# A change to a kernel

A Trainium2 kernel in Tile. Each change is traced through the code before it is run; then its result is given, and at the end why.

## The inputs

From the reference program:

~~~python
D_MODEL = 1024
BATCH = 1
SEQ = 512
DEPTH = 1
SSM_WIDTH = D_MODEL // 2
SSM_GROUP = 16
SSM_GROUPS = SSM_WIDTH // SSM_GROUP
SSM_STATE = 64
SSM_CHUNK_MAX = 512
DT_MIN = 1e-3
DT_MAX = 1e-1
ATTN_HEADS = 8
HEAD_DIM = 64
ATTN_WIDTH = ATTN_HEADS * HEAD_DIM
IDX_HEADS = 8
IDX_DIM = 64
IDX_SCALE = (IDX_HEADS * IDX_DIM) ** -0.5
TOPK_MAX = 256
Q_BLOCK = 128
RMS_EPS = 1e-6
IN_WIDTHS = (
    SSM_WIDTH,
    SSM_WIDTH,
    ATTN_WIDTH,
    HEAD_DIM,
    HEAD_DIM,
    ATTN_WIDTH,
    IDX_HEADS * IDX_DIM,
    IDX_DIM,
    IDX_HEADS,
    D_MODEL,
    D_MODEL,
)
IN_COLS = sum(IN_WIDTHS)
IN_SPLITS = tuple(int(s) for s in np.cumsum(IN_WIDTHS)[:-1])
N_HEADS = 16
HEAD_DIM_2 = D_MODEL // N_HEADS
D_ATTN = N_HEADS * HEAD_DIM_2
BLOCK_Q = 128
SB_SCALE = HEAD_DIM_2 ** -0.5
POOL_WINDOWS = (2, 4, 8, 16)
N_POOL_GROUPS = len(POOL_WINDOWS)
D_POOL = D_MODEL
POOL_GROUP_DIM = D_POOL // N_POOL_GROUPS
IN_COLS_2 = sum(SPLITS)
EPS = 1e-6
def setup_inputs(seed=0):
    out = dict(first_inputs(seed))
    for name, value in second_inputs(seed + 1).items():
        if name != "x":
            out[name + "_2"] = value
    return out
def setup_inputs(seed=0):
    import zlib
    import numpy as np
    out = dict(_drawn_inputs(seed))
    spreads = {}
    factors = {'norm_g': 8.0,
     'b_mod': 8.0,
     'a_re': 64.0,
     'a_im': 64.0,
     'b_re': 64.0,
     'b_im': 64.0,
     'c_re': 64.0,
     'c_im': 64.0,
     'log_dt': 64.0,
     'b_glu': 30.366,
     'final_g': 2.806,
     'norm_gain_2': 5.691,
     'b_ada_2': 8.0,
     'pool_scale_2': 5.416}
    for name, (base, spread) in spreads.items():
        noise = np.random.default_rng([zlib.crc32(name.encode()), seed]).standard_normal(out[name].shape)
        drawn = base * np.exp(spread * noise) if base else spread * noise
        out[name] = __import__('jax').numpy.asarray(drawn.astype(out[name].dtype))
    for name, factor in factors.items():
        out[name] = (out[name] * factor).astype(out[name].dtype)
    return out
~~~

## The kernel

This version passes the check below. Parts that the changes do not touch are left out, as marked.

~~~python
import math
from collections import deque
from contextlib import ExitStack
import numpy as np
import concourse.bacc as bacc
import concourse.bass as bass
import concourse.tile as tile
from concourse import mybir
from concourse._compat import with_exitstack
from concourse.bass_utils import run_bass_kernel_spmd
F32 = mybir.dt.float32
F32R = mybir.dt.float32r
BF = mybir.dt.bfloat16
I32 = mybir.dt.int32
AF = mybir.ActivationFunctionType
OP = mybir.AluOpType
PSUM = bass.MemoryType.PSUM
DRAM = bass.MemoryType.DRAM
D = 1024
S = 512
EPS = 1e-6
NEG = -1.0e30
MAGIC = 1.5 * 2.0 ** 23
TWO_PI = 2.0 * math.pi
# ... lines 25 to 27 left out
PI_MAX = float(np.nextafter(np.float32(math.pi), np.float32(0)))
LN2_HI = 0.693359375
LN2_LO = math.log(2.0) - 0.693359375
OFF = {0: 0, 1: 512, 3: 896, 2: 1024}
QOFF = {3: 0, 2: 512, 0: 896, 1: 1024}
LOGEXP = "natural_log_exp_and_others"
VECS = (("c", 0, 8), ("c_2", 8, 8), ("norm_g", 16, 8), ("b_mod", 24, 16), ("norm_gain_2", 40, 8),
        ("b_ada_2", 48, 16), ("b_glu", 64, 8), ("d_skip", 72, 4), ("pool_scale_2", 76, 8))
NVEC = 84
class Mod:
    def __init__(self, ws, w, a, c):
        self.ws, self.w, self.a, self.c, self.n, self.done = ws, w, a, c, 0, None
        self.items = []
    def add(self):
        i = len(self.items)
        self.items.append(self.ws.add([self.w[i * 256:(i + 1) * 256, self.a:self.a + D]], 2, [None],
                                      order=False)[0][0])
        self.ws.order.append(self)
    def step(self):
        ws, V = self.ws, self.ws.nc.vector
# ... lines 48 to 60 left out
    def finish(self):
        while self.n < 4:
            self.ws.step()
        return self.acc
class Weights:
    LIVE = 3
    def __init__(self, nc, raws, his, los, new_acc):
        self.nc, self.raws, self.his, self.los, self.new_acc = nc, raws, his, los, new_acc
        self.items, self.raw, self.parts, self.order, self.uses = [], {}, {}, [], {}
        self.left = []
        self.loaded = self.pos = self.live = self.used = 0
        self.own, self.pooled = {}, set()
    def add(self, srcs, K, cuts, uses=1, order=True, own=None):
        i = len(self.items)
        self.items.append((srcs, K, sum(x.shape[1] for x in srcs), cuts))
        self.left.append(len(cuts))
        ids = [(i, j) for j in range(len(cuts))]
        for p in ids:
            self.uses[p] = uses
            if own:
                self.own[p] = own
        if order:
            self.order += ids
        return ids
    def load(self, upto=10 ** 9):
        while self.loaded < min(upto, len(self.items)) and self.loaded - self.used < 2:
            i = self.loaded
            srcs, K, n, _ = self.items[i]
            t = self.raws.tile([128, 2048], F32, name="raw")[:, :K * n].rearrange("p (k n) -> p k n", k=K)
            o = 0
            for s in srcs:
                w = s.shape[1]
                self.last = self.nc.sync.dma_start(t[:, :, o:o + w], s.rearrange("(k p) n -> p k n", p=128)).ins
                o += w
            self.raw[i] = t
            self.loaded += 1
    def taken(self, i):
        self.left[i] -= 1
        if self.left[i] == 0:
            del self.raw[i]
            self.used += 1
        self.load()
    def split(self, p):
# ... lines 104 to 109 left out
        else:
            self.live += 1
            tiles = [pool.tile([128, 1024], F32R, name=nm)[:, :K * n].rearrange("p (k n) -> p k n", k=K)
# ... lines 113 to 119 left out
    def step(self):
        p = self.order[self.pos]
        self.pos += 1
        if isinstance(p, tuple):
            self.split(p)
        else:
            p.step()
    def ahead(self):
        self.load()
        mod = False
        while self.pos < len(self.order):
            p = self.order[self.pos]
            if isinstance(p, tuple):
                if p not in self.own and self.live >= self.LIVE or p[0] not in self.raw:
                    return
            elif mod or p.items[p.n] not in self.raw:
                return
            mod = mod or not isinstance(p, tuple)
            self.step()
    def get(self, p):
        while p not in self.parts:
            self.step()
        return self.parts[p]
    def done(self, p):
        self.uses[p] -= 1
        if self.uses[p] == 0 and p not in self.own:
            self.live -= 1
class Tables:
    SETS = {AF.Exp: LOGEXP, AF.Ln: LOGEXP, AF.Silu: "silu_and_others", AF.Sin: "silu_and_others",
            AF.Sigmoid: "sigmoid_and_others", AF.Gelu_apprx_tanh: "gelu_apprx_tanh_and_others"}
    def __init__(self, tc):
        self.tc, self.set, self.load, self.phase = tc, None, None, []
    def after(self, later, earlier):
        self.tc.add_manual_dep(later.ins, earlier.ins.name,
                               mybir.DependencyInfo(mybir.DependencyClass.NoSync, mybir.DependencyReason.DATA),
                               reason="activation tables")
    def __call__(self, out, x, func, **kw):
        s = self.SETS[func]
        if s != self.set:
            load = self.tc.nc.scalar.preload_act_table_set(s)
            for i in self.phase or ([self.load] if self.load else []):
                self.after(load, i)
            self.set, self.load, self.phase = s, load, []
        i = self.tc.nc.scalar.activation(out, x, func, **kw)
        self.after(i, self.load)
        self.phase.append(i)
class Rows:
    def __init__(self, tiles):
        self.t = tiles
    def __getitem__(self, i):
        return self.t[i // 4][:, i % 4]
@with_exitstack
def tile_two_hybrid_blocks(ctx: ExitStack, tc: tile.TileContext, A: dict, out: bass.AP):
    nc = tc.nc
    TAB = Tables(tc)
    V, ACT, G, PE = nc.vector, nc.scalar, nc.gpsimd, nc.tensor
    const = ctx.enter_context(tc.tile_pool(name="const", bufs=1))
    raws = ctx.enter_context(tc.tile_pool(name="raws", bufs=2))
    his = ctx.enter_context(tc.tile_pool(name="his", bufs=3))
    los = ctx.enter_context(tc.tile_pool(name="los", bufs=3))
    qp = ctx.enter_context(tc.tile_pool(name="qp", bufs=1))
    fp = ctx.enter_context(tc.tile_pool(name="fp", bufs=4))
    sm = ctx.enter_context(tc.tile_pool(name="sm", bufs=2))
    accp = ctx.enter_context(tc.tile_pool(name="accp", bufs=1))
    dr = ctx.enter_context(tc.tile_pool(name="dr", bufs=1, space=DRAM))
    pj = ctx.enter_context(tc.tile_pool(name="pj", bufs=2, space=PSUM))
    tp = ctx.enter_context(tc.tile_pool(name="tp", bufs=2, space=PSUM))
    aop = ctx.enter_context(tc.tile_pool(name="aop", bufs=1, space=PSUM))
    bigs = ctx.enter_context(ExitStack())
    mm = {}
    def banks(bufs, n):
        bigs.close()
        mm["big"] = bigs.enter_context(tc.tile_pool(name="big", bufs=bufs, space=PSUM, reuse_waits="tile"))
        mm["i"], mm["n"] = 0, n
    def tpt():
        mm["j"] = mm.get("j", 0) + 1
        if mm["j"] % 5 < 2:
            return tps()
        return mm["big"].tile([128, 512], F32, name="pb", tag="pb")
    def pjt(n=512):
        mm["i"] += 1
        if mm["i"] % mm["n"] < 2:
            return pj.tile([128, n], F32, name="pj")
        return mm["big"].tile([128, n], F32, name="pb", tag="pb")
    banks(1, 2)
    SHORT = (0, 1, 2, 5, 10, 11, 12, 15, 16, 17)
    phase = ctx.enter_context(ExitStack())
    cur = {}
    def new_phase():
        phase.close()
        cur["q"] = phase.enter_context(tc.tile_pool(name="qs", bufs=1, reuse_waits="tile"))
    new_phase()
    def Q(i, shape=None, dt=F32, **kw):
        t = (cur["q"] if i in SHORT else qp).tile([128, 2048], dt, name=f"q{i}", tag=f"q{i}")
        return t if shape is None else t.rearrange(shape, **kw)
    def Q4(i, dt=F32):
        return Q(i, "p (b f) -> p b f", dt, b=4)
    def Q2(i, dt=F32):
        return Q(i, "p (b f) -> p b f", dt, b=2)
    def f1(name="f1", dt=F32, n=S):
        return fp.tile([128, n], dt, name=name, tag="f1")
    def tps():
        return tp.tile([128, 512], F32, name="tps")
    def split(h, l, src):
        ACT.copy(h, src)
        V.tensor_sub(l, src, h.bitcast(F32))
    def bc(t, n):
        return t.unsqueeze(len(t.shape)).to_broadcast(list(t.shape) + [n])
    def run(g):
        for _ in g:
            pass
    X = [Q2(0), Q2(1)]
    for tb in range(4):
        nc.sync.dma_start(X[tb // 2][:, tb % 2], A["x"][0, tb * 128:(tb + 1) * 128])
    ident = const.tile([128, 128], F32)
    G.memset(ident, 0.0)
    G.affine_select(ident, ident, pattern=[[-1, 128]], base=0, channel_multiplier=1,
                    compare_op=OP.not_equal, fill=1.0)
    ones = const.tile([128, 128], F32)
    G.memset(ones, 1.0)
    trif = f1("trif", n=128)
    G.memset(trif, -1.0)
    G.affine_select(trif, trif, pattern=[[-1, 128]], base=0, channel_multiplier=1,
                    compare_op=OP.is_ge, fill=0.0)
    cidx = const.tile([128, 64], F32)
    G.iota(cidx, pattern=[[1, 64]], base=0, channel_multiplier=0, allow_small_or_imprecise_dtypes=True)
    adj = const.tile([128, 4, 16], F32, name="adj")
    G.iota(adj, pattern=[[0, 4], [1, 16]], base=1, channel_multiplier=0, allow_small_or_imprecise_dtypes=True)
    nones = const.tile([128, 128], F32R)
    V.tensor_scalar(nones, ones, -1.0, None, op0=OP.mult)
    ntri = const.tile([128, 128], F32R)
    V.tensor_copy(ntri, trif)
    hw = f1("hw", F32R)
    V.tensor_scalar(hw.rearrange("p (a b) -> p a b", a=4), ones.unsqueeze(1).to_broadcast([128, 4, 128]), 1.0, None, op0=OP.mult)
    scr = Q(5)
    vrs = {0: scr[:40, 1024:1152], 40: scr[:NVEC - 40, 1152:1280]}
    for name, o, n in VECS:
        src = A[name]
        while len(src.shape) > 1:
            src = src[0]
        a = o // 40 and 40
        (G if a else ACT).dma_start(vrs[a][o - a:o - a + n], src[:n * 128].rearrange("(a b) -> a b", b=128))
    wm = A["w_mod"][0].rearrange("(k p) n -> p k n", p=128)
    mods = [Q(i, "p (s k n) -> p s k n", s=2, k=8) for i in (3, 4, 7, 10, 11, 12, 17, 6)]
    def load_mod(f):
        for i in range(2):
            a = (1 - i) * D + f * 128
            nc.sync.dma_start(mods[f][:, i], wm[:, :, a:a + 128])
    load_mod(0)
    ws = Weights(nc, raws, his, los, lambda: accp.tile([128, D], F32, name="acc", tag="acc"))
    w_in, w_in2 = A["w_in"][0], A["w_in_2"][0]
    def cuts(K, widths):
        o, r = 0, []
        for w in widths:
            r.append((slice(0, K), slice(o, o + w)))
            o += w
        return r
    def units(w, a, n, mods=()):
        r = []
        for b in range(a, a + n, 256):
            r += ws.add([w[:, b:b + 256]], 8, cuts(8, (128, 128)))
            for m in mods:
                m.add()
        return r
    KH = [(slice(0, 4), slice(0, 256)), (slice(4, 8), slice(0, 256))]
    def pair(a, b):
        t = {}
        def get():
            if not t:
                t[0] = [Q(i, "p (k n) -> p k n", F32R, k=8) for i in (a, b)]
            return t[0]
        return get
    def tunits(w, a, own=None):
        return ws.add([w[:, a:a + 256]], 8, KH, uses=4, own=own)
    cs = const.tile([128, 16], F32)
    c1, c2 = cs[:, 0:8], cs[:, 8:16]
    W = {}
    W["kw"] = ws.add([w_in[:, 2688:2760], w_in[:, 1536:1664]], 8, cuts(8, (72, 128)))
    W["qi"] = ws.add([w_in[:, 2176:2432]], 8, cuts(8, (128, 128)), own=pair(8, 9))
    ws.pooled.update(W["kw"] + W["qi"])
    W["qi"] += units(w_in, 2432, 256)
# ... lines 301 to 303 left out
    W["shift2"] = Mod(ws, A["w_ada_2"][0], 0, c2)
    W["gate"] = Mod(ws, A["w_mod"][0], 2 * D, c1)
    modq = deque([W[n] for n in ("scale2", "shift2", "gate") for _ in range(4)])
    def spot(n):
        for _ in range(n):
            modq.popleft().add()
    for n, a, c in (("za", 512, (1, 1)), ("zb", 1664, (1, 1)), ("q", 1024, (0, 0)), ("gb", 3784, (0, 0, 0, 0))):
        W[n] = []
        for i, m in enumerate(c):
            W[n] += units(w_in, a + 256 * i, 256)
            spot(m)
    wg = A["w_glu"][0]
    W["glu"] = []
    for a in (0, 256):
        W["glu"] += ws.add([wg[:, a:a + 128], wg[:, 512 + a:640 + a], wg[:, a + 128:a + 256],
                            wg[:, 640 + a:768 + a]], 4, cuts(4, (256, 256)), uses=2)
    spot(4)
    W["ab"] = []
    for a in (0, 512):
        pb = ws.add([A["w_b_o"][0][:, a:a + 512]], 4, cuts(4, (256, 256)), uses=2, order=False)
        pa = ws.add([A["w_a_o"][0][:, a:a + 512]], 4, cuts(4, (256, 256)), uses=2, order=False)
        for x, y in zip(pa, pb):
            W["ab"].append((x, y))
            ws.order += [x, y] if len(W["ab"]) <= 0 else [y, x]
        spot(2)
    wo = A["w_out"][0]
    W["out"] = []
    for i in range(4):
        W["out"].append(tunits(wo, 256 * i, pair(8, 9) if i == 3 else None))
        spot((0, 0, 0, 0)[i])
    W["v2"] = [tunits(w_in2, 2 * D + 256 * i, pair(5, 12) if i == 0 else None) for i in range(4)]
    W["k2"], W["q2"], W["z2"] = [], [], []
    ZP = (1, 0, 0, 0, 1, 1, 1, 2, 2)
    for m in range(-1, 9):
        if m < 7:
            c = (m + 1) * 128
            k, q = ws.add([w_in2[:, D + c:D + c + 128], w_in2[:, c:c + 128]], 8, cuts(8, (128, 128)))
            W["k2"].append(k)
            W["q2"].append(q)
        for _ in range(ZP[m] if m >= 0 else 0):
            c = 3 * D + len(W["z2"]) * 128
            W["z2"] += ws.add([w_in2[:, c:c + 128]], 8, cuts(8, (128,)))
    ws.pooled.update(W["q2"][1::2])
    W["u"], W["zp"], W["pool"] = [], [], []
    for a in range(0, D, 256):
# ... lines 349 to 353 left out
    for a in range(0, D, 256):
        W["ma"] += units(w_in2, 6 * D + a, 256)
        if a < D - 256:
            W["ba"] += units(A["w_branch_a_2"][0], a, 256)
            W["mb"] += units(w_in2, 7 * D + a, 256)
        else:
            W["mb"] += units(w_in2, 7 * D + a, 256)
            W["ba"] += units(A["w_branch_a_2"][0], a, 256)
        W["bb"] += units(A["w_branch_b_2"][0], a, 256)
        W["gate2"].add()
    wo = A["w_out_2"][0]
    W["out2"] = [tunits(wo, 0), tunits(wo, 256), tunits(wo, 512), tunits(wo, 768, pair(10, 11))]
    load_mod(1)
    ws.load(1)
# ... lines 368 to 379 left out
    CW = scr[:, 1024:2048].rearrange("p (r j e n) -> p r j e n", r=2, j=4, e=2)
    vc = const.tile([128, NVEC], F32)
    warm = mm["big"].tile([128, 1536], F32, name="big")
    for i in range(12):
        PE.matmul(warm[:, :512], ntri, hw, start=True, stop=True)
    for a, b in ((0, 40), (40, NVEC)):
        tv = tps()
        PE.transpose(tv[:, :b - a], vrs[a][:b - a], ident[:b - a, :b - a])
        V.tensor_copy(vc[:, a:b], tv[:, :b - a])
        if a == 0:
            TAB(cs, vc[:, 0:16], AF.Silu)
    def modcols(m):
        acc = m.finish()
        ps = tps()
        for j in range(8):
            PE.matmul(ps[:, j:j + 1], acc[:, j * 128:(j + 1) * 128], ones[:, 0:1], start=True, stop=True)
        return ps[:, :8]
    def modscale(m, gain, bias, dst):
        V.tensor_add(dst, modcols(m), vc[:, bias + 8:bias + 16])
        V.scalar_tensor_tensor(dst, dst, 1.0, vc[:, gain:gain + 8], op0=OP.add, op1=OP.mult)
    def modshift(m, bias, dst):
        V.tensor_add(dst, modcols(m), vc[:, bias:bias + 8])
    def modgate(m, bias, gain, gf):
        g = gf[:, :D]
        G.dma_start(g, bias[2 * D:3 * D].rearrange("(a n) -> a n", a=1).to_broadcast([128, D]))
        G.dma_start(gf[:, D:], gain.rearrange("(a n) -> a n", a=1).to_broadcast([128, D]))
        acc = m.finish()
        for j in range(2):
            ps = tps()
            PE.matmul(ps, ones, acc[:, j * 512:(j + 1) * 512], start=True, stop=True)
            V.tensor_add(g[:, j * 512:(j + 1) * 512], ps, g[:, j * 512:(j + 1) * 512])
    def sumsq(x, ss):
        junk = f1("junk", BF, D)[:, :x.shape[1]]
        ACT.activation(junk, x, AF.Square, accum_out=ss)
    def rsqrt(v):
        n = v.shape[1]
        r0 = sm.tile([128, n], F32, name="r0", tag=f"r0{n}")
        TAB(r0, v, AF.Ln)
        TAB(r0, r0, AF.Exp, scale=-0.5)
        t = sm.tile([128, n], F32, name="rt", tag=f"rt{n}")
        V.tensor_mul(t, r0, r0)
        V.scalar_tensor_tensor(t, t, -0.5, v, op0=OP.mult, op1=OP.mult)
        V.scalar_tensor_tensor(r0, t, 1.5, r0, op0=OP.add, op1=OP.mult)
        return r0
    def exp_exact(dst, src):
        shp = list(src.shape)
        key = "x".join(str(z) for z in shp[1:])
        nm = sm.tile(shp, F32, name="ex_t", tag="ext" + key, bufs=1)
        kk = sm.tile(shp, F32, name="ex_k", tag="exk" + key, bufs=1)
        x = sm.tile(shp, F32, name="ex_x", tag="exx" + key, bufs=1)
        V.tensor_scalar(x, src, 88.0, -88.0, op0=OP.min, op1=OP.max)
        V.tensor_scalar(nm, x, 1.0 / math.log(2.0), MAGIC + 127.0, op0=OP.mult, op1=OP.add)
        V.tensor_scalar(kk, nm, MAGIC + 127.0, None, op0=OP.subtract)
        V.scalar_tensor_tensor(x, kk, -LN2_HI, x, op0=OP.mult, op1=OP.add)
        V.scalar_tensor_tensor(x, kk, -LN2_LO, x, op0=OP.mult, op1=OP.add)
# ... lines 435 to 437 left out
        V.tensor_scalar(nm.bitcast(I32), nm.bitcast(I32), 23, None, op0=OP.logical_shift_left)
        V.scalar_tensor_tensor(dst, kk, 1.0, nm, op0=OP.add, op1=OP.mult)
    def reduce_angle(r, th, k):
        V.tensor_scalar(k, th, 1.0 / TWO_PI, MAGIC, op0=OP.mult, op1=OP.add)
        V.tensor_scalar(k, k, MAGIC, None, op0=OP.subtract)
        V.scalar_tensor_tensor(r, k, -PI_C1, th, op0=OP.mult, op1=OP.add)
        V.scalar_tensor_tensor(r, k, -PI_C2, r, op0=OP.mult, op1=OP.add)
        V.scalar_tensor_tensor(r, k, -PI_C3, r, op0=OP.mult, op1=OP.add)
    def sincos(s, c, r, t):
        V.tensor_scalar(r, r, PI_MAX, -PI_MAX, op0=OP.min, op1=OP.max)
        TAB(s, r, AF.Sin)
        TAB(t, r, AF.Sin, scale=0.5)
        V.tensor_mul(t, t, t)
        V.tensor_scalar(c, t, -2.0, 1.0, op0=OP.mult, op1=OP.add)
    gs2 = const.tile([128, 8], F32)
    sh2 = const.tile([128, 8], F32)
    W["scale2"].done = lambda m: modscale(m, 40, 48, gs2)
    W["shift2"].done = lambda m: modshift(m, 48, sh2)
    T = {}
    A16 = dict(a=16, d=8)
    PADQ = "p (a d q) -> p a d q"
    def s5_params():
# ... lines 460 to 462 left out
        PR, PI, NR = (P1[:, 1536 + 128 * i:1664 + 128 * i].rearrange("p (m a) -> p m a", m=8) for i in range(3))
        ps = tps()
        V.tensor_copy(prow[:, 2].rearrange("a (b n) -> a b n", b=2), bc(ldt, 64))
        for r in range(3):
            PE.transpose(ps[:, r * 16:(r + 1) * 16], prow[:, r], ident[:16, :16])
        s5 = sm.tile([128, 3, 16], F32, name="s5", bufs=1)
        V.tensor_copy(s5, ps[:, :48].rearrange("p (a b) -> p a b", a=3))
        ar, ai = s5[:, 0], s5[:, 1]
        def st(nm, shp=(16,)):
            return sm.tile([128] + list(shp), F32, name=nm, bufs=1)
# ... lines 473 to 527 left out
    def s5_ba():
        bb, PR, PI = T["bb"], T["PR"], T["PI"]
        BA = [Q(11, PADQ, **A16), Q(12, PADQ, **A16)]
        tq = Q(6, PADQ, **A16)
        def outer(o, x, y):
            G.tensor_tensor(o[:, :, 1:], x.unsqueeze(2).to_broadcast([128, 16, 7, 16]),
                            bc(y[:, :7].rearrange("p m a -> p a m"), 16), op=OP.mult)
# ... lines 535 to 540 left out
    def s5_e():
# ... lines 542 to 546 left out
        E = Q(10, "p (r a c) -> p r a c", r=2, a=16)
        phi, phh, phl = th[:, 1], st("phh"), st("phl")
        V.tensor_scalar(phh, phi, 384.0, None, op0=OP.add)
        V.tensor_scalar(phh, phh, 384.0, None, op0=OP.subtract)
# ... lines 551 to 556 left out
        V.tensor_tensor(x0, bc(phh, 64), cb, op=OP.mult)
        V.tensor_scalar(x1, x0, 1.0 / TWO_PI, MAGIC, op0=OP.mult, op1=OP.add)
        V.tensor_scalar(x1, x1, MAGIC, None, op0=OP.subtract)
# ... lines 560 to 562 left out
        V.tensor_tensor(x2, bc(phl, 64), cb, op=OP.mult)
# ... lines 564 to 578 left out
    def s5_bat():
        BA = T["BA"]
        BAT = [Q(4, "p (a x) -> p a x", a=16), Q(5, "p (a x) -> p a x", a=16)]
        T["BAT"] = BAT
        for r in range(2):
            for q4 in range(4):
                ps = tps()
                for j in range(4):
                    a = q4 * 4 + j
                    PE.transpose(ps[:, j * 128:(j + 1) * 128], BA[r][:, a].rearrange("p d q -> p (d q)"), ident)
                ACT.copy(BAT[r][:, q4 * 4:(q4 + 1) * 4], ps.rearrange("p (a x) -> p a x", a=4))
                yield
    def s5_w():
        Cr, Ci, PR, PI, NR = T["Cr"], T["Ci"], T["PR"], T["PI"], T["NR"]
        WR, WI = Q(6, PADQ, **A16), Q(7, PADQ, **A16)
        tq = T["tqw"]
        G.tensor_scalar(NR, PR, -1.0, None, op0=OP.mult)
        def outer(o, x, y):
            G.tensor_tensor(o, x.unsqueeze(2).to_broadcast([128, 16, 8, 16]),
                            bc(y.rearrange("p m a -> p a m"), 16), op=OP.mult)
        outer(WR, Cr, PR)
        outer(tq, Ci, PI)
        G.tensor_tensor(WR, WR, tq, op=OP.subtract)
        outer(WI, Ci, NR)
        outer(tq, Cr, PI)
        G.tensor_tensor(WI, WI, tq, op=OP.subtract)
        T.update(WR=WR, WI=WI)
    def s5_scan(h):
        U, BAT, E, coef = T["U"], T["BAT"], T["E"], T["coef"]
        sv = [mm["big"].tile([128, 512], F32, name="pb", tag="pb").rearrange("p (a c) -> p a c", a=8)
# ... lines 609 to 620 left out
        SP, H = T["SP"], T["H"]
# ... lines 622 to 639 left out
    def s5_k():
        WR, WI, Cr, nCi, bd = T["WR"], T["WI"], T["Cr"], T["nCi"], T["bd"]
        ks = Q(11)[:32].rearrange("p (a x) -> p a x", a=16)
        ps = tps()
# ... lines 644 to 654 left out
        KF = [Q(8, "p (a x) -> p a x", a=16), Q(9, "p (a x) -> p a x", a=16)]
# ... lines 656 to 664 left out
    def s5_y():
        U, KF, WR, WI, H = T["U"], T["KF"], T["WR"], T["WI"], T["H"]
        Y = Q(10, "p (g c) -> p g c", g=32)
# ... lines 668 to 711 left out
    ss4 = sm.tile([128, 4], F32, name="ss4", bufs=1)
    for tb in range(4):
# ... lines 714 to 716 left out
    for tb in range(4):
# ... lines 718 to 722 left out
    gs = const.tile([128, 8], F32)
    sh = const.tile([128, 8], F32)
    hh, hl = Rows([Q4(13, F32R), Q4(14, F32R)]), Rows([Q4(15, F32R), Q4(16, F32R)])
    macc = Q(2, "p (f s n) -> p f s n", f=8, s=2)
    pmod = aop.tile([128, 512], F32, name="ao")
    for f in range(8):
        px = tps()
        for tb in range(4):
            PE.transpose(px[:, tb * 128:(tb + 1) * 128], X[tb // 2][:, tb % 2, f * 128:(f + 1) * 128], ident)
        pm = pmod[:, 2 * f:2 * f + 2]
        acc = macc[:, f]
# ... lines 734 to 748 left out
        G.tensor_tensor(hl[f], hf, hh[f].bitcast(F32), op=OP.subtract)
# ... lines 750 to 760 left out
    def unit(p, xh, xl, post, m0=0, M=128, ps=None, every=None):
        h, l = ws.get(p)
        K = h.shape[1]
        if ps is None:
            ps = pjt()
        for k in range(K):
            a, b = h[:, k, m0:m0 + M], l[:, k, m0:m0 + M]
            PE.matmul(ps[:M], a, xh[k], start=k == 0, stop=False)
            PE.matmul(ps[:M], a, xl[k], start=False, stop=False)
            PE.matmul(ps[:M], b, xh[k], start=False, stop=k == K - 1)
            if every or k == K // 2 - 1:
                yield
        ws.done(p)
        ws.ahead()
        post(ps)
        yield
    def unit_t(parts, tb, xh, xl, post):
        ps = pjt(256)
        t = slice(tb * 128, (tb + 1) * 128)
        for i, p in enumerate(parts):
            h, l = ws.get(p)
            for k in range(4):
                a, b = xh[4 * i + k][:, t], xl[4 * i + k][:, t]
                PE.matmul(ps, a, h[:, k], start=i == k == 0, stop=False)
                PE.matmul(ps, b, h[:, k], start=False, stop=False)
                PE.matmul(ps, a, l[:, k], start=False, stop=i == 1 and k == 3)
            ws.done(p)
        ws.ahead()
        post(ps)
        yield
    class Fill:
        def __init__(self):
            self.q = deque()
        def add(self, g):
            self.q.append(g)
        def half(self, n=1):
            while n > 0 and self.q:
                try:
                    next(self.q[0])
                    n -= 1
                except StopIteration:
                    self.q.popleft()
        def drain(self):
            while self.q:
                self.half()
    F = Fill()
    xd = dr.tile([512, 512], F32, name="xd")
    yd = dr.tile([512, 512], F32, name="yd")
    gad = dr.tile([1024, 512], F32, name="gad")
    gbd = dr.tile([1024, 512], F32, name="gbd")
    zad = dr.tile([1024, 512], F32, name="zad")
    x2d = dr.tile([512, 1024], F32, name="x2d")
    BK = Q(17)
    bias = BK[:, :1280]
    kD = BK[:, 1280:1792]
    kiH = const.tile([128, S], F32R, name="kiH")
    kiL = const.tile([128, S], F32R, name="kiL")
    wiT = const.tile([128, 4, 8], F32, name="wiT")
    vT = const.tile([128, 4, 64], F32, name="vT")
    qi = [Q4(4, F32R), Q4(9, F32R)]
    HALF = (slice(0, 64), slice(64, 128))
    def post_kiwi(ps):
        t = f1("kw")
        V.tensor_copy(t[:72], ps[:72])
        for e, p in enumerate(HALF):
            V.tensor_copy(kiH[p], t[:64])
            G.tensor_tensor(kiL[p], t[:64], kiH[HALF[0]].bitcast(F32), op=OP.subtract)
        p2 = tps()
        for tb in range(4):
            PE.transpose(p2[:, tb * 72:(tb + 1) * 72], t[:72, tb * 128:(tb + 1) * 128], ident[:72, :72])
        V.tensor_copy(wiT, p2[:, :288].rearrange("p (t x) -> p t x", t=4)[:, :, 64:])
    def post_kv(ps):
        t = f1("kv")
        V.tensor_copy(t, ps)
        G.dma_start(kD[0:64], t[0:64])
        G.dma_start(kD[64:128], t[0:64])
        p2 = tps()
        for tb in range(4):
            PE.transpose(p2[:, tb * 128:(tb + 1) * 128], t[:, tb * 128:(tb + 1) * 128], ident)
        V.tensor_copy(vT, p2.rearrange("p (t x) -> p t x", t=4)[:, :, 64:])
    def pairs(q, i, s=1.0):
        def post(ps):
            for e, p in enumerate(HALF):
                h, l = q[e][p], q[e][HALF[1 - e]]
                if i is not None:
                    h, l = h[:, i], l[:, i]
                ACT.mul(h, ps[p], s)
                V.scalar_tensor_tensor(l, ps[p], s, h.bitcast(F32), op0=OP.mult, op1=OP.subtract)
        return post
    def spill(d, i):
        def post(ps):
            t = f1("sp")
            ACT.copy(t, ps)
            ACT.dma_start(d[i * 128:(i + 1) * 128], t)
        return post
    def post_xa(i):
        def post(ps):
            t = f1("xa")
            ACT.copy(t.rearrange("p (j c) -> p j c", j=8), ps.rearrange("p (c j) -> p j c", j=8))
            ACT.dma_start(xd[i * 128:(i + 1) * 128], t)
        return post
    def scores(qb):
        N = 128 * (qb + 1)
# ... lines 864 to 881 left out
        G.affine_select(dg, dg, pattern=[[-1, 128]], base=0, channel_multiplier=1,
                        compare_op=OP.is_ge, fill=-1.0e38)
    def topk(qb):
        N = 128 * (qb + 1)
        o = QOFF[qb]
        s = bias[:, o:o + N]
        for r in range(16):
            m8 = sm.tile([128, 8], F32, name="m8")
            V.max(m8, s)
            V.match_replace(s, m8, s, -3.0e38)
            if r % 2:
                yield
        V.tensor_scalar(s, s, -2.0e38, NEG, op0=OP.is_gt, op1=OP.mult)
    b3 = mm["big"].tile([128, 1536], F32, name="big")
    b4 = [b3[:, i * 512:(i + 1) * 512] for i in range(3)]
    def post_qi(ps):
        pairs(qi, 0)(b4[0])
        pairs(qi, 1)(ps)
    side = [unit(p, hh, hl, post, M=M, ps=ps, every=1) for p, post, M, ps in
            ((W["kw"][0], post_kiwi, 72, None), (W["kw"][1], post_kv, 128, None),
             (W["qi"][0], lambda ps: None, 128, b4[0]), (W["qi"][1], post_qi, 128, b4[1]),
             (W["qi"][2], pairs(qi, 2), 128, b4[2]))]
# ... lines 904 to 909 left out
    G.affine_select(b0, b0, pattern=[[-1, 128]], base=0, channel_multiplier=1,
                    compare_op=OP.is_ge, fill=NEG)
    def chainit(*gs):
        for g in gs:
            yield from g
    def weave(n, *strands):
        for i in range(n):
            F.half()
            for g, first, every, steps in strands:
                if i >= first and (i - first) % every == 0:
                    for _ in range(steps):
                        next(g, None)
    def hp(g, off=None):
        while True:
            with tc.high_priority(off):
                try:
                    next(g)
                except StopIteration:
                    return
            yield
    def once(f):
        f()
        yield
# ... lines 933 to 940 left out
    U = Q(3, "p (g c) -> p g c", g=32)
# ... lines 942 to 958 left out
    za, zb = Q4(5), Q4(1)
    def silu(dst):
        return lambda ps: TAB(dst, ps, AF.Silu)
# ... lines 962 to 975 left out
    def heads():
        PT = [None, None]
# ... lines 978 to 982 left out
        def logits(h):
            p = HALF[h % 2]
            z = mm["big"].tile([128, 1536], F32, name="big")
# ... lines 986 to 989 left out
            L = Q(6 if h % 2 else 11)[:, :1280]
            mx = sm.tile([128, 4], F32, name="mx")
# ... lines 992 to 994 left out
            nm = sm.tile([128, 4], F32, name="nm")
            V.tensor_scalar(nm, mx, -0.125, None, op0=OP.mult)
            den = sm.tile([128, 4], F32, name="dn")
# ... lines 998 to 1001 left out
        def norm(h):
            L, den = state[h]
            rc = sm.tile([128, 4], F32, name="rc")
            V.reciprocal(rc, den)
            for qb, o, N in blocks:
                V.tensor_scalar(L[:, o:o + N], L[:, o:o + N], rc[:, qb:qb + 1], None, op0=OP.mult)
        def tr(h):
            L, _ = state.pop(h)
            pt = Q((9, 7, 8, 4)[h % 4])
            PT[h % 2] = pt
            for kbs, o, n in (((0,), 0, 512), ((1, 3), 512, 512), ((2,), 1024, 256)):
# ... lines 1013 to 1017 left out
                if kbs == (0,):
                    ACT.copy(pt[:, o:o + n], ps[:, :n])
                else:
                    V.tensor_copy(pt[:, o:o + n], ps[:, :n])
        def av(h):
            ao = aop.tile([128, 512], F32, name="ao")
            for kb in range(4):
                for e in range(2):
                    PE.matmul(ao[e * 64:(e + 1) * 64, kb * 128:], vT[:, kb],
                              PT[e][:, OFF[kb]:OFF[kb] + 512 - 128 * kb], start=kb == 0, stop=kb == 3)
            V.tensor_mul(zb[:, h // 2], ao, zb[:, h // 2])
        for h in range(9):
            if h < 8:
# ... lines 1031 to 1040 left out
    for i in range(8):
        F.half()
        if i % 2:
            next(hg)
    for i in range(8):
        F.add(unit(W["gb"][i], hh, hl, spill(gbd, i)))
    gg = None
    for i in range(16):
        F.half()
        if i % 2 or i > 10:
            next(hg, None)
        if i == 4:
            gg = s5_gelu()
            next(gg)
        elif i in (6, 8):
            next(gg)
        elif i == 10:
            run(gg)
# ... lines 1059 to 1061 left out
    def glu_b(i):
        def post(ps):
            t = ysg[i] = f1("sg")
            TAB(t, ps, AF.Sigmoid, bias=vc[:, 68 + i:69 + i])
        return post
    def glu_a(i):
        def post(ps):
            t = ysg.pop(i)
            V.scalar_tensor_tensor(t, ps, vc[:, 64 + i:65 + i], t, op0=OP.add, op1=OP.mult)
            V.tensor_mul(t, t, za[:, i])
            split(ph[:, i], pl[:, i], t)
        return post
    for i in range(4):
        p = W["glu"][i]
        F.add(unit(p, yh, yl, glu_b(i), 128))
        F.add(unit(p, yh, yl, glu_a(i), 0))
    for i in range(16):
        F.half()
        if i % 2:
            next(hg, None)
    run(hg)
    bh, bl = Q4(14, F32R), Q4(4, F32R)
    for i in range(4):
        split(bh[:, i], bl[:, i], zb[:, i])
    GA, GB = Rows([Q4(8), Q4(9)]), Rows([Q4(6), Q4(7)])
    for t, d in ((GA, gad), (GB, gbd)):
        for j in range(2):
            G.dma_start(t.t[j], d[j * 512:(j + 1) * 512].rearrange("(b p) f -> p b f", p=128))
    X = [Q2(2), Q2(1)]
    for tb in range(4):
        G.dma_start(X[tb // 2][:, tb % 2], A["x"][0, tb * 128:(tb + 1) * 128])
    ph, pl, bh, bl = Rows([ph]), Rows([pl]), Rows([bh]), Rows([bl])
    mh, ml = Rows([Q4(15, F32R), Q4(16, F32R)]), Rows([Q4(10, F32R), Q4(11, F32R)])
    banks(3, 5)
    def post_ab(t, i, last):
        def post(ps):
            TAB(t[i], t[i], AF.Sigmoid)
            V.tensor_mul(t[i], ps, t[i])
            if last:
                V.tensor_add(GA[i], GA[i], GB[i])
                split(mh[i], ml[i], GA[i])
        return post
    for j in range(4):
        pa, pb = W["ab"][j]
        side = [(pa, ph, pl, GA), (pb, bh, bl, GB)]
        if j >= 0:
            side.reverse()
        for n in (0, 1, 2, 3):
            k, i = n // 2, 2 * j + n % 2
            p, xh, xl, t = side[k]
            F.add(unit(p, xh, xl, post_ab(t, i, k == 1), i % 2 * 128))
    for i in range(32):
        F.half()
        if i == 4:
            GF = Q(17)
            modgate(W["gate"], A["b_mod"][0], A["final_g"], GF)
    def residual(c, tb, scale=lambda tb: 1.0):
        def post(ps):
            s = slice(c * 256, (c + 1) * 256)
            t = f1("rs", n=256)
            V.tensor_mul(t, ps, GF[:, s])
            x = X[tb // 2][:, tb % 2, s]
            V.scalar_tensor_tensor(x, x, scale(tb), t, op0=OP.mult, op1=OP.add)
        return post
    H2h, H2l = Rows([Q4(13, F32R), Q4(14, F32R)]), Rows([Q4(3, F32R), Q4(4, F32R)])
    XG = Q2(0)
    A_B = (slice(0, 768), slice(768, D))
    def normed(x, xg, gain):
        ss = sm.tile([128, 2, 2], F32, name="ss", tag="ss")
        for i, s in enumerate(A_B):
            (V if i else G).tensor_tensor(xg[:, s], x[:, s], gain[:, s], op=OP.mult)
            sumsq(x[:, s], ss[:, 0, i:i + 1])
            sumsq(xg[:, s], ss[:, 1, i:i + 1])
            if i == 0:
                yield
        v = sm.tile([128, 2], F32, name="v")
# ... lines 1138 to 1142 left out
    rx = const.tile([128, 4], F32, name="rx")
    def chain(tb):
        y, xg = X[tb // 2][:, tb % 2], XG[:, tb % 2]
        r = yield from normed(y, xg, GF[:, D:])
        V.tensor_scalar(y, xg, r[:, 1:2], None, op0=OP.mult)
        V.tensor_copy(rx[:, tb:tb + 1], r[:, 0:1])
        nc.sync.dma_start(x2d[tb * 128:(tb + 1) * 128], xg)
        yield
        t = slice(tb * 128, (tb + 1) * 128)
        for j in range(2):
            ps = tps()
            for f in range(4):
                PE.transpose(ps[:, f * 128:(f + 1) * 128], y[:, (j * 4 + f) * 128:(j * 4 + f + 1) * 128], ident)
            hf = f1("hf").rearrange("p (b f) -> p b f", b=4)
            for f in range(4):
                c = j * 4 + f
                ACT.activation(H2h[c][:, t], ps[:, f * 128:(f + 1) * 128], AF.Identity,
                               scale=gs2[:, c:c + 1], bias=sh2[:, c:c + 1])
                V.tensor_scalar(hf[:, f], ps[:, f * 128:(f + 1) * 128], gs2[:, c:c + 1], sh2[:, c:c + 1],
                                op0=OP.mult, op1=OP.add)
            for p in (0, 2):
                G.tensor_tensor(H2l.t[j][:, p:p + 2, t], hf[:, p:p + 2], H2h.t[j][:, p:p + 2, t].bitcast(F32), op=OP.subtract)
        yield
    for c in range(2):
        for tb in range(4):
            F.add(unit_t(W["out"][c], tb, mh, ml, residual(c, tb)))
            F.drain()
    cg = [chain(tb) for tb in range(4)]
    V2 = None
    def post_v(c, tb):
        return lambda ps: ACT.copy(V2[tb // 2][:, tb % 2, c * 256:(c + 1) * 256], ps)
    for tb in range(4):
        for c in (2, 3):
            F.add(unit_t(W["out"][c], tb, mh, ml, residual(c, tb)))
            F.drain()
            next(cg[tb])
        if tb:
            next(cg[tb - 1])
    V2 = [Q2(6), Q2(7)]
    for tb in range(4):
        if tb == 1:
            next(cg[3])
        for c in (0, 1):
            F.add(unit_t(W["v2"][c], tb, H2h, H2l, post_v(c, tb)))
        F.drain()
    for c in (2, 3):
        for tb in range(4):
            F.add(unit_t(W["v2"][c], tb, H2h, H2l, post_v(c, tb)))
    F.drain()
    AO = Rows([Q4(8), Q4(9)])
    banks(1, 2)
    new_phase()
    def stick_tiles(name, n, cols, dt=F32):
        return [cur["q"].tile([128, cols], dt, name=f"{name}{i}") for i in range(n)]
    wb, spb, wT = stick_tiles("wb", 4, 1280), stick_tiles("sp", 2, 1280), stick_tiles("wT", 4, 1280)
    kq = [stick_tiles(f"kq{i}_", 5, 512, F32R) for i in range(2)]
    keep, = stick_tiles("keep", 1, 1280)
    G.memset(keep, 1.0)
    for qb in range(4):
        o = QOFF[qb] + 128 * qb + 127
        G.memset(keep[:, o:o + 1], 0.0)
    def stick_z(h):
        k, q, kl = kq[h // 2 % 2][h % 2], kq[h // 2 % 2][2 + h % 2], kq[h // 2 % 2][4]
        p = HALF[h % 2]
        z = mm["big"].tile([128, 1536], F32, name="big")
        for qb in (3, 2, 0, 1):
            o, N = QOFF[qb], 128 * qb + 128
            t = slice(qb * 128, (qb + 1) * 128)
            PE.matmul(z[:, o:o + N], q[:, t], k[:, :N], start=qb != 0, stop=False)
            PE.matmul(z[:, o:o + N], q[p, t], kl[p, :N], start=False, stop=qb != 2)
        w, sp = wb[h % 4], spb[h % 2]
        ACT.copy(w, z[:, :1280])
        dg = w.rearrange("p (a b) -> p a b", b=128)
        for d, a in ((dg[:, 3:8:3], [[0, 2]]), (dg[:, 7:10:2], [[0, 2]])):
            G.affine_select(d, d, pattern=a + [[-1, 128]], base=0, channel_multiplier=1,
                            compare_op=OP.is_gt, fill=NEG)
        V.tensor_scalar(sp, w, 40.0, None, op0=OP.min)
        TAB(sp, sp, AF.Exp)
    def stick_sp(h):
        w, sp = wb[h % 4], spb[h % 2]
        TAB(sp, sp, AF.Ln, bias=1.0)
        V.tensor_max(sp, sp, w)
        V.tensor_tensor_scan(sp[:, ::-1], keep[:, ::-1], sp[:, ::-1], 0.0, op0=OP.mult, op1=OP.add)
        G.tensor_tensor(w, w, sp, op=OP.subtract)
        TAB(w, w, AF.Exp)
    def stick_t(h):
        w, t = wb[h % 4], wT[h % 4]
        ps = (tps(), tps(), aop.tile([128, 512], F32, name="ao"))
        for z, kbs, o, n in zip(ps, ((0,), (1, 3), (2,)), (0, 512, 1024), (512, 512, 256)):
            for kb in kbs:
                for qb in range(kb, 4):
                    c = OFF[kb] + (qb - kb) * 128 - o
                    i = QOFF[qb] + kb * 128
                    PE.transpose(z[:, c:c + 128], w[:, i:i + 128], ident)
            (V.tensor_copy if o == 512 else ACT.copy)(t[:, o:o + n], z[:, :n])
    def stick_av(m):
        ao = pjt()
        for kb in range(4):
            for e in range(2):
                PE.matmul(ao[e * 64:(e + 1) * 64, kb * 128:],
                          V2[kb // 2][:, kb % 2, m * 128 + e * 64:m * 128 + (e + 1) * 64],
                          wT[(2 * m + e) % 4][:, OFF[kb]:OFF[kb] + 512 - 128 * kb], start=kb == 0, stop=kb == 3)
        V.tensor_copy(AO[m], ao)
    def post_k(m):
        def post(ps):
            t = kq[m % 2]
            for e, p in enumerate(HALF):
                ACT.copy(t[e][p], ps[p])
                V.tensor_sub(t[4][p], ps[p], t[e][p].bitcast(F32))
                V.tensor_copy(t[e][HALF[1 - e]], t[e][p].bitcast(F32))
        return post
    def spill_v(d, i):
        def post(ps):
            t = f1("sp")
            V.tensor_copy(t, ps)
            G.dma_start(d[i * 128:(i + 1) * 128], t)
        return post
    def kqunits(m):
        F.add(unit(W["k2"][m], H2h, H2l, post_k(m)))
        F.add(unit(W["q2"][m], H2h, H2l, pairs(kq[m % 2][2:4], None, 0.125)))
    kqunits(0)
    F.drain()
    zi = iter(range(8))
    for m in range(9):
        if m < 7:
            kqunits(m + 1)
        for i in range(ZP[m]):
            i = next(zi)
            F.add(unit(W["z2"][i], H2h, H2l, spill_v(zad, i)))
        n, done = len(F.q) * 2, 0
        for i in range(6):
            h = 2 * m + i // 3
            if i % 3 == 0 and h < 16:
                stick_z(h)
            if i % 3 == 1 and h < 16:
                stick_sp(h)
            if i % 3 == 2 and 1 <= h <= 16:
                stick_t(h - 1)
            t = min(n, n * (i + 1) // 3)
            F.half(t - done)
            done = t
            if i == 5 and m > 0:
                stick_av(m - 1)
    F.drain()
    banks(3, 5)
    new_phase()
    ZA = Rows([Q4(0), Q4(1)])
# ... lines 1290 to 1301 left out
    PAH, PAL = Rows([Q4(10, F32R), Q4(11, F32R)]), Rows([Q4(12, F32R), Q4(5, F32R)])
    PBH, PBL = Rows([Q4(6, F32R), Q4(7, F32R)]), Rows([Q4(17, F32R), Q4(15, F32R)])
    def pa_split(i):
        TAB(ZA[i], ZA[i], AF.Silu)
        V.tensor_mul(AO[i], AO[i], ZA[i])
        split(PAH[i], PAL[i], AO[i])
    zs = {}
    def post_u(g, e):
        def post(ps):
            u = uu[0]
            ACT.copy(u[:, 16:], ps)
            cur = u
            for lv in range(g + 1):
                nx = uu[1 + lv % 2]
                d = 1 << lv
                G.tensor_tensor(nx[:, 16:], cur[:, 16:], cur[:, 16 - d:16 + S - d], op=OP.add)
                cur = nx
            V.tensor_mul(cur[:, 16:32], cur[:, 16:32], adj[:, g])
            V.scalar_tensor_tensor(cur[:, 16:], cur[:, 16:], 1.0 / (2 << g), u[:, 16:], op0=OP.mult, op1=OP.subtract)
            split(dd[:, e], dd[:, 2 + e], cur[:, 16:])
        return post
    def post_zp(i):
        def post(ps):
            z = zs[i] = f1("zs")
            TAB(z, ps, AF.Silu)
        return post
    def post_pool(i):
        def post(ps):
            z = zs.pop(i)
            V.scalar_tensor_tensor(z, ps, vc[:, 76 + i:77 + i], z, op0=OP.mult, op1=OP.mult)
            split(PBH[i], PBL[i], z)
        return post
    for g in range(4):
        for e in range(2):
            F.add(unit(W["u"][2 * g + e], H2h, H2l, post_u(g, e)))
        for e in range(2):
            F.add(unit(W["zp"][2 * g + e], H2h, H2l, post_zp(2 * g + e)))
        for e in range(2):
            F.add(unit(W["pool"][g], Rows([dd[:, 0:2]]), Rows([dd[:, 2:4]]), post_pool(2 * g + e), e * 128))
        F.half(4)
        pa_split(2 * g)
        F.half(4)
        pa_split(2 * g + 1)
        F.drain()
    M = Rows([Q4(8), Q4(9)])
    SG = Q4(16)
    GF = Q(2)
    X = [Q2(0), Q2(1)]
    for tb in range(4):
        G.dma_start(X[tb // 2][:, tb % 2], x2d[tb * 128:(tb + 1) * 128])
    def gate(p, t):
        F.add(unit(p, H2h, H2l, lambda ps: TAB(t, ps, AF.Sigmoid)))
    def br_a(i, e):
        F.add(unit(W["ba"][i], PAH, PAL, lambda ps: V.tensor_mul(M[i], ps, SG[:, e])))
    def br_b(i, e):
        def post(ps):
            V.tensor_mul(SG[:, 2 + e], ps, SG[:, 2 + e])
            V.tensor_add(M[i], M[i], SG[:, 2 + e])
        F.add(unit(W["bb"][i], PBH, PBL, post))
# ... lines 1361 to 1383 left out
        for tb in range(4):
            F.add(unit_t(W["out2"][c], tb, mh, ml, residual(c, tb, lambda tb: rx[:, tb:tb + 1])))
    F.drain()
    def final(tb):
        x = X[tb // 2][:, tb % 2]
        y = YO[:, tb % 2]
        ss = sm.tile([128, 2], F32, name="ss2", tag="ss2")
# ... lines 1391 to 1395 left out
        v = sm.tile([128, 1], F32, name="v1")
# ... lines 1397 to 1404 left out
    YO = Q2(17)
    for tb in range(4):
# ... lines 1407 to 1411 left out
def kernel(**inputs):
    arrays = {n: np.asarray(a) for n, a in inputs.items()}
    nc = bacc.Bacc("TRN2", target_bir_lowering=False, num_devices=1)
    aps = {n: nc.dram_tensor(n, a.shape, mybir.dt.from_np(a.dtype), kind="ExternalInput").ap()
           for n, a in arrays.items()}
    out = nc.dram_tensor("out_0_dram", (1, S, D), F32, kind="ExternalOutput").ap()
    with tile.TileContext(nc, schedule_with_timeline_sim=True) as tc:
        tile_two_hybrid_blocks(tc, aps, out)
    r = run_bass_kernel_spmd(nc, [arrays], core_ids=[0])
    return r.results[0]["out_0_dram"]
~~~

## The check

Each version is built for the chip and then run in the instruction-level simulator with its race detector on. The run must end, and the outputs must be finite and agree with the reference within bounds. A version can fail by a data race, a semaphore race, a deadlock, NaN or inf, wrong values, a read of memory that it has not written, or a refusal by the build. The simulator fills memory that was never written with NaN and refuses most reads of bytes that still belong to an earlier tile. Tile gives a tile its slot at its first write; tiles of one tag take their slots in the order in which the code first writes them, while other ready work may be reordered; a deadlock over slots is found when the kernel is built. The race detector takes semaphore waits and drains, with what follows from them, as order. Queue order serves between TensorE's matmuls and transposes, except in the row-tile case below; on another engine it does not order a compute instruction's write after an earlier compute instruction's read, whatever the distance. It also counts as data races, when nothing orders them, two engines on one PSUM bank and 32-partition quadrant, reads included; two matmuls from different row tiles of one tiling mode into one bank and quadrant; and two Pool instructions in which different Q7 cores both read or both write the same 16 partitions, the cores being counted from each operand's start partition. A wait on an engine's compute instruction covers its earlier compute instructions. Most reads of SBUF or PSUM bytes last written under another tensor's name are refused, padding included.

## Change 1, to the kernel above

~~~diff
--- before.py
+++ after.py
@@ -1194,23 +1194,26 @@
     new_phase()
     def stick_tiles(name, n, cols, dt=F32):
         return [cur["q"].tile([128, cols], dt, name=f"{name}{i}") for i in range(n)]
-    wb, spb, wT = stick_tiles("wb", 4, 1280), stick_tiles("sp", 2, 1280), stick_tiles("wT", 4, 1280)
-    kq = [stick_tiles(f"kq{i}_", 5, 512, F32R) for i in range(2)]
+    wb, spb, wT = stick_tiles("wb", 3, 1280), stick_tiles("sp", 2, 1280), stick_tiles("wT", 4, 1280)
+    kq = [stick_tiles(f"kq{i}_", 7, 512, F32R) for i in range(2)]
     keep, = stick_tiles("keep", 1, 1280)
     G.memset(keep, 1.0)
     for qb in range(4):
         o = QOFF[qb] + 128 * qb + 127
         G.memset(keep[:, o:o + 1], 0.0)
     def stick_z(h):
-        k, q, kl = kq[h // 2 % 2][h % 2], kq[h // 2 % 2][2 + h % 2], kq[h // 2 % 2][4]
-        p = HALF[h % 2]
+        e, t = h % 2, kq[h // 2 % 2]
+        k, q = t[e], t[2 + e]
+        side = ((HALF[e], t[2 + e], t[4]), (HALF[1 - e], t[5], t[6]))
         z = mm["big"].tile([128, 1536], F32, name="big")
         for qb in (3, 2, 0, 1):
             o, N = QOFF[qb], 128 * qb + 128
-            t = slice(qb * 128, (qb + 1) * 128)
-            PE.matmul(z[:, o:o + N], q[:, t], k[:, :N], start=qb != 0, stop=False)
-            PE.matmul(z[:, o:o + N], q[p, t], kl[p, :N], start=False, stop=qb != 2)
-        w, sp = wb[h % 4], spb[h % 2]
+            c = slice(qb * 128, (qb + 1) * 128)
+            PE.matmul(z[:, o:o + N], q[:, c], k[:, :N], start=qb != 0, stop=False)
+            for i, (p, qh, kl) in enumerate(side):
+                n = slice(i * N // 2, (i + 1) * N // 2)
+                PE.matmul(z[:, o:o + N][:, n], qh[p, c], kl[p, n], start=False, stop=qb != 2 and i == 1)
+        w, sp = wb[h % 3], spb[h % 2]
         ACT.copy(w, z[:, :1280])
         dg = w.rearrange("p (a b) -> p a b", b=128)
         for d, a in ((dg[:, 3:8:3], [[0, 2]]), (dg[:, 7:10:2], [[0, 2]])):
@@ -1219,14 +1222,14 @@
         V.tensor_scalar(sp, w, 40.0, None, op0=OP.min)
         TAB(sp, sp, AF.Exp)
     def stick_sp(h):
-        w, sp = wb[h % 4], spb[h % 2]
+        w, sp = wb[h % 3], spb[h % 2]
         TAB(sp, sp, AF.Ln, bias=1.0)
         V.tensor_max(sp, sp, w)
         V.tensor_tensor_scan(sp[:, ::-1], keep[:, ::-1], sp[:, ::-1], 0.0, op0=OP.mult, op1=OP.add)
         G.tensor_tensor(w, w, sp, op=OP.subtract)
         TAB(w, w, AF.Exp)
     def stick_t(h):
-        w, t = wb[h % 4], wT[h % 4]
+        w, t = wb[h % 3], wT[h % 4]
         ps = (tps(), tps(), aop.tile([128, 512], F32, name="ao"))
         for z, kbs, o, n in zip(ps, ((0,), (1, 3), (2,)), (0, 512, 1024), (512, 512, 256)):
             for kb in kbs:
@@ -1250,6 +1253,14 @@
                 ACT.copy(t[e][p], ps[p])
                 V.tensor_sub(t[4][p], ps[p], t[e][p].bitcast(F32))
                 V.tensor_copy(t[e][HALF[1 - e]], t[e][p].bitcast(F32))
+                G.tensor_copy(t[6][HALF[1 - e]], t[4][p].bitcast(F32))
+        return post
+    def post_q(m):
+        def post(ps):
+            t = kq[m % 2]
+            pairs(t[2:4], None, 0.125)(ps)
+            for e, p in enumerate(HALF):
+                G.tensor_copy(t[5][HALF[1 - e]], t[2 + e][p].bitcast(F32))
         return post
     def spill_v(d, i):
         def post(ps):
@@ -1259,7 +1270,7 @@
         return post
     def kqunits(m):
         F.add(unit(W["k2"][m], H2h, H2l, post_k(m)))
-        F.add(unit(W["q2"][m], H2h, H2l, pairs(kq[m % 2][2:4], None, 0.125)))
+        F.add(unit(W["q2"][m], H2h, H2l, post_q(m)))
     kqunits(0)
     F.drain()
     zi = iter(range(8))
~~~

### Trace

1. The hunks, in order.
 - `stick_tiles("wb", 3, 1280)` replaces 4 tiles. `kq` goes from 5 to 7 tiles of 512 F32R per set, two sets, all in the `qs` pool.
 - `stick_z`: the one low-part matmul per query block becomes two, on `side[0]` and `side[1]`, each over half of the block's N key columns of the PSUM tile `z`. The `wb` index becomes `h % 3`.
 - `stick_sp` and `stick_t`: index `h % 3`.
 - `post_k`: two `G.tensor_copy` into `t[6][HALF[1 - e]]`.
 - New `post_q(m)`: the old `pairs(...)` call, then two `G.tensor_copy` into `t[5][HALF[1 - e]]`.
 - `kqunits` passes `post_q(m)` instead of the bare `pairs`.

2. Space in the second `qs` phase, in bytes per partition: wb 3 x 5120 = 15360, sp 2 x 5120 = 10240, wT 4 x 5120 = 20480, kq 14 x 2048 = 28672, keep 5120. The sum is 79872; before the change it was 76800. The `SHORT` list has ten indices, and `Q` gives each a [128, 2048] tile of 8192 bytes, so a phase with all ten tags holds 81920. Indices 0, 1, 2, 5, 10, 11, 12, 15, 16 and 17 all appear in `Q` calls of the first phase. The new sum is below what that phase already occupies, with 2048 bytes over.

3. Can three `wb` tiles hold the pipeline? The loop issues, for each h, `stick_z(h)`, `stick_sp(h)`, then `stick_t(h - 1)`.
 - Trip h = 0 writes wb0, and `stick_t(-1)` is skipped.
 - h = 1 writes wb1, then `stick_t(0)` reads wb0. h = 2 writes wb2, then wb1 is read.
 - h = 3 writes wb0, whose reader `stick_t(0)` was issued two trips earlier. Middle trip h = 8 writes wb2, last read by `stick_t(5)` in trip 6.
 - h = 15 writes wb0, last read by `stick_t(12)` in trip 13; h = 16 only runs `stick_t(15)` on wb0.
 The tiles are allocated once, so this is a write after a tracked read. Every reader precedes the overwrite in program order, and Tile emits the wait.

4. Who writes the new operands before `stick_z` reads them? For e = 0, `side` reads `t[2][0:64]`, `t[4][0:64]`, `t[5][64:128]`, `t[6][64:128]`. For e = 1 it reads `t[3][64:128]`, `t[4][64:128]`, `t[5][0:64]`, `t[6][0:64]`. `post_k` writes both halves of `t[4]` and, through `t[6][HALF[1 - e]]`, both halves of `t[6]`. `pairs` writes `h = q[e][p]`, so `t[2 + e][HALF[e]]` is the high part of q, and `post_q` copies it to `t[5][HALF[1 - e]]`. `kqunits(0)` followed by `F.drain()` writes set 0 before `stick_z(0)`; set m + 1 is queued in trip m and its shares are issued by i = 2, before trip m + 1. All bytes have writers under these names.

5. Is the arithmetic kept? The former term was q_hi times k_lo over all N columns. Now columns [0, N/2) take it from partitions HALF[e] and [N/2, N) from the copies in the other half. For qb = 3 that is 0:256 and 256:512, for qb = 2 it is 0:192 and 192:384, for qb = 0 it is 0:64 and 64:128, for qb = 1 it is 0:128 and 128:256. Each column gets the term once, on the sum that the full matmul began. The start flags are unchanged: qb = 2 starts bank 1 and qb = 0 overwrites its own columns with clear bits. The values are equal in exact arithmetic.

6. Are the Pool copies legal? `G.tensor_copy` reads `t[4]` or `t[2 + e]`, which are SBUF, and writes SBUF, so the ban on PSUM operands does not apply. Source and destination start at partitions 0 and 64 or the reverse, in different tensors. The e = 0 and e = 1 copies write disjoint halves, and a repeat two sets later has the same start partitions and so the same cores. No other Pool instruction touches `t[4]`, `t[5]` or `t[6]`. The reads of ACT's and VectorE's results are cross-engine dependencies that Tile waits on.

7. Which banks do the two new matmuls write? `z` has 1536 fp32 columns, three banks of 512. With QOFF = {3: 0, 2: 512, 0: 896, 1: 1024}, qb = 3 is columns 0:512, bank 0. qb = 2 is 512:896, bank 1; qb = 0 is 896:1024, bank 1; qb = 1 is 1024:1280, bank 2. The two column halves of every block therefore lie in one bank. The stationary operand `qh[p, c]` has 128 columns, so each output covers all 128 partitions and all four quadrants.

8. Which row tiles do they use? For h = 0, qb = 3: `PE.matmul(z[:, 0:512], q[:, c], k[:, :512], ...)` spans 128 rows. Then i = 0 has p = slice(0, 64), contraction 64 on rows 0-63, into columns 0:256. Then i = 1 has p = slice(64, 128), rows 64-127, into columns 256:512. The Trainium skill (TensorE page) says the row position follows from where the operands start in SBUF, and that matmuls on distinct row groups run concurrently. These are two row tiles of one 64-row mode, adjacent in the code, into bank 0 and all quadrants.

9. Does something order them? The columns are disjoint, but the Trainium skill (PSUM page) states that different row tiles may not access one bank at the same time, that software must synchronise them, and that such writes raise a collision. Under Tile, same-bank pairs on TensorE get queue order only, which does not suffice across row tiles, and here both write one bank of `z`. A wait of the i = 1 matmul can only be on the Pool copies into `t[5]` and `t[6]`. Those depend on `post_k` and `post_q`, not on the i = 0 matmul, so no wait covers its completion.

10. Was the pair already there? Formerly each `z` had one row-tile position per head, `q[p, t]` with fixed p, interleaved with full-array matmuls, which are another mode. The opposite half came only with the next head's `z`, and the `big` pool under `banks(1, 2)` has one buffer, so that `z` waits for `ACT.copy(w, z[:, :1280])`. That ACT wait supplied the order. The change puts both halves into one `z` with no read between them.

11. Other places: the left-out `split` and `step` bodies do not bear on this. `stick_av` uses column tiles of full contraction and is unchanged.

12. Weighing: space, slot reuse, initialisation and arithmetic close. The unordered pair in `for i, (p, qh, kl) in enumerate(side)` occurs in every block of every head, first at h = 0, qb = 3, on any schedule that keeps the two close in the queue, and no wait separates them on any. The race detector counts two row tiles of one mode in one bank and quadrant. The forecast is a data race on PSUM bank 0 of `z`.

Verdict before the run: it fails with a data race (chance of passing: 4 in 100).

### Result

The version failed with a data race.

~~~text
PsumBankConflict: PSUM bank conflict (core 0): PE WRITE(big_4879) and the earlier PE WRITE(big_4879) both use PSUM bank 5, partitions 0-31, and nothing orders them: the earlier instruction is PE instruction #2660 and engine PE is only synchronized with PE instructions through #2643. PSUM collision: two Tensor Engine matmuls from different row tiles (stationary operands at SBUF partitions 0 and 64, tiling mode 64x128) write the same PSUM bank quadrant (partitions 0-127 and 0-127) without ordering. The PE array runs different row tiles of one tiling mode concurrently; on trn2 this is NRT error 1004 (PSUM_COLLISION) at 4 or more fp32 columns per matmul and silently wrong sums at 1-2 columns.
Prior Instruction I-4881 :  PE Matmult out=[dt.float32@big_4879_set:[[1536, 128], [1, 256]]] in=[dt.float32r@kq0_4_4785_set:[[512, 64], [1, 256]], dt.float32r@kq0_2_4783_set+384:[[512, 64], [1, 128]]] start_tensor_calc=False stop_tensor_calc=False tile_size=(64, 128) tile_position=(0, 0) 
Current Instruction I-4882 :  PE Matmult wait:S[Pool_49]>=95 out=[dt.float32@big_4879_set+256:[[1536, 128], [1, 256]]] in=[dt.float32r@kq0_6_4787_set+33024:[[512, 64], [1, 256]], dt.float32r@kq0_5_4786_set+33152:[[512, 64], [1, 128]]] start_tensor_calc=False stop_tensor_calc=True tile_size=(64, 128) tile_position=(64, 0) 
~~~

## Trying a fix

Steps 8 and 9 found this fault: I-4881 at tile_position (0, 0) writes columns 0:256 of big_4879, I-4882 at (64, 0) writes 256:512, both in bank 5. The latter's `Pool_49` wait does not cover the former. Each bank needs one row tile per `z`.

~~~diff
--- before.py
+++ after.py
@@ -1211,7 +1211,9 @@
             c = slice(qb * 128, (qb + 1) * 128)
             PE.matmul(z[:, o:o + N], q[:, c], k[:, :N], start=qb != 0, stop=False)
-            for i, (p, qh, kl) in enumerate(side):
-                n = slice(i * N // 2, (i + 1) * N // 2)
-                PE.matmul(z[:, o:o + N][:, n], qh[p, c], kl[p, n], start=False, stop=qb != 2 and i == 1)
+        for qb in (3, 2, 1, 0):
+            o, N = QOFF[qb], 128 * qb + 128
+            c = slice(qb * 128, (qb + 1) * 128)
+            p, qh, kl = side[qb in (0, 2)]
+            PE.matmul(z[:, o:o + N], qh[p, c], kl[p, :N], start=False, stop=qb != 2)
         w, sp = wb[h % 3], spb[h % 2]
         ACT.copy(w, z[:, :1280])
~~~

Blocks 3 and 1 use `side[0]` in the first and third banks of `z`; blocks 2 and 0 share `side[1]` in the second. No bank sees both row tiles within a head, and the ACT read separates heads. All columns still get one low term after their high term. Space is unchanged. The remaining risk is a fault later in the run that the early stop hid, such as a hazard of the new Pool copies. Chance of passing: 88 in 100.

The patched version passed the check.

The run confirms that separate banks for the two row tiles cure the fault; the patched version was not run on a chip. "Each bank needs one row tile per `z`" is too strong: a wait between the two tiles would also order them. The split of one block over both tiles is given up: `side[0]` takes 768 columns, `side[1]` 512. Columns 384:512 of `t[6]` are copied but not read by PE.

## Why change 1 failed

The rule that decides the case is on the Trainium skill's PSUM page: different row tiles of one tiling mode may not write one PSUM bank and quadrant at the same time, and software must order them. Before the change, each `z` had one `p` for its low-part matmuls, and the ACT read of `z` stood between heads. A chip would be harmed: at 256 columns the message gives PSUM_COLLISION, error 1004.

The trace in hindsight. The deciding steps are 8 and 9, and they hold. Recounted, the space sum is 79872 against 81920, the `wb` slots (15 % 3 = 0) hold, and 896:1024 lies in bank 1. Step 11 dismisses left-out `split` and `step` bodies, which neither result tests by itself. The message reports one pair, so step 12's "every block of every head" rests on the printed loop. The patched version keeps three `wb` tiles, seven `kq` tiles per set and the four Pool copies per set, and passes, which supports steps 2, 3, 4 and 6. Step 5's column halves no longer apply to it, since each block's low part is one matmul again.

To carry over. When a change splits a TensorE contraction over two partition halves, check that the matmuls of the two row tiles write different PSUM banks or different 32-partition quadrants, or that a wait or an explicit drain orders them; disjoint columns in one bank and quadrant and queue order do not suffice.
